# A change to a kernel

A Trainium2 kernel in Tile for eight cores. Each change is traced through the code before it is run; then its result is given, and at the end why.

## The reference

~~~python
import jax, jax.numpy as jnp
from jax import lax
import numpy as np
D_MODEL = 1024
BATCH = 1
SEQ = 512
DEPTH = 1
CHUNK = 64
POOL_WINDOWS = (2, 4, 8, 16)
POOL_GROUPS = len(POOL_WINDOWS)
D_POOL = D_MODEL // 2
POOL_GC = D_POOL // POOL_GROUPS
RWKV_HEAD = 64
D_RWKV = D_MODEL
RWKV_HEADS = D_RWKV // RWKV_HEAD
D_DECAY_LORA = 64
D_AAA_LORA = 64
D_GATE_LORA = 160
D_FF = 4 * D_MODEL
N_BRANCH = 2
D_SHIFTED = 3 * D_RWKV + D_DECAY_LORA + D_AAA_LORA + D_GATE_LORA
D_IN = D_POOL + D_SHIFTED + N_BRANCH * D_MODEL
SHIFT_SPLITS = (D_RWKV, 2 * D_RWKV, 3 * D_RWKV, 3 * D_RWKV + D_DECAY_LORA,
                3 * D_RWKV + D_DECAY_LORA + D_AAA_LORA)
ALPHA = (2 * DEPTH) ** 0.25
BETA = (8 * DEPTH) ** -0.25
LN_EPS = 1e-5
GN_EPS = 64e-5
kernel_name = "hybrid_pool_rwkv7_adaln_deepnorm"
def layer_norm(x, g, b, eps):
    xf = x.astype(jnp.float32)
    mu = jnp.mean(xf, axis=-1, keepdims=True)
    var = jnp.mean(jnp.square(xf - mu), axis=-1, keepdims=True)
    return (xf - mu) * lax.rsqrt(var + eps) * g.astype(jnp.float32) + b.astype(jnp.float32)
def token_shift(p):
    return jnp.pad(p, ((0, 0), (1, 0), (0, 0)))[:, :-1]
def multiscale_pool(u):
    b, s, _ = u.shape
    ug = u.astype(jnp.float32).reshape(b, s, POOL_GROUPS, POOL_GC)
    cs = jnp.cumsum(ug, axis=1)
    count = jnp.arange(1, s + 1, dtype=jnp.float32)
    outs = []
    for gi, w in enumerate(POOL_WINDOWS):
        cg = cs[:, :, gi]
        lag = jnp.pad(cg[:, : s - w], ((0, 0), (w, 0), (0, 0)))
        cnt = jnp.minimum(count, float(w))
        outs.append((cg - lag) / cnt[None, :, None] - ug[:, :, gi])
    return jnp.stack(outs, axis=2)
def pool_branch(u, pool_mix, pool_scale, w_up):
    b, s, _ = u.shape
    m = multiscale_pool(u)
    m = jnp.einsum('bsgc,gcd->bsgd', m, pool_mix.astype(jnp.float32)).reshape(b, s, D_POOL)
    m = (m * pool_scale.astype(jnp.float32)).astype(u.dtype)
    return m @ w_up
def wkv7_scan(r, decay, k, v, kk, a):
    b, s, h, n = r.shape
    def to_chunks(z):
        return jnp.moveaxis(z, 1, 0).reshape(s // CHUNK, CHUNK, b, h, n)
    seqs = tuple(to_chunks(z) for z in (r, decay, k, v, -kk, kk * a))
    def step(state, inp):
        r_t, w_t, k_t, v_t, a_t, b_t = inp
        sa = jnp.einsum('bhvk,bhk->bhv', state, a_t)
        state = (state * w_t[:, :, None, :] + sa[..., None] * b_t[:, :, None, :]
                 + v_t[..., None] * k_t[:, :, None, :])
        return state, jnp.einsum('bhvk,bhk->bhv', state, r_t)
    def chunk_step(state, chunk_inp):
        return lax.scan(step, state, chunk_inp)
    state0 = jnp.zeros((b, h, n, n), jnp.float32)
    _, out = lax.scan(chunk_step, state0, seqs)
    return jnp.moveaxis(out.reshape(s, b, h, n), 0, 1)
def rwkv7_branch(ps, mu, w0, w_decay_up, a0, w_aaa_up, w_gate_up, k_k, k_a, r_k, gn_g, gn_b, w_up):
    b, s, _ = ps.shape
    xs = ps + (token_shift(ps) - ps) * mu
    r, k, v, xw, xa, xg = jnp.split(xs, SHIFT_SPLITS, axis=-1)
    w = -jax.nn.softplus(-(w0 + jnp.tanh(xw) @ w_decay_up)) - 0.5
    decay = jnp.exp(-jnp.exp(w.astype(jnp.float32)))
    a = jax.nn.sigmoid(a0 + xa @ w_aaa_up)
    g = jax.nn.sigmoid(xg) @ w_gate_up
    def heads(z):
        return z.astype(jnp.float32).reshape(b, s, RWKV_HEADS, RWKV_HEAD)
    kk = heads(k * k_k)
    kk = kk / jnp.maximum(jnp.linalg.norm(kk, axis=-1, keepdims=True), 1e-12)
    k = k * (1 + (a - 1) * k_a)
    rh, kh, vh = heads(r), heads(k), heads(v)
    o = wkv7_scan(rh, heads(decay), kh, vh, kk, heads(a))
    o = layer_norm(o, gn_g.reshape(RWKV_HEADS, RWKV_HEAD), gn_b.reshape(RWKV_HEADS, RWKV_HEAD), GN_EPS)
    o = o + jnp.sum(rh * kh * r_k.astype(jnp.float32), axis=-1, keepdims=True) * vh
    o = (o.reshape(b, s, D_RWKV) * g.astype(jnp.float32)).astype(ps.dtype)
    return o @ w_up
def setup_float32(seed: int = 0) -> dict:
    key = jax.random.key(0)
    ks = jax.random.split(key, 28)
    L = DEPTH
    def nrm(k, shape, scale):
        return jax.random.normal(k, shape, jnp.float32) * scale
    return {
        "x": nrm(ks[0], (BATCH, SEQ, D_MODEL), 1.0),
        "c": nrm(ks[1], (BATCH, D_MODEL), 1.0),
        "w_ada": nrm(ks[2], (L, D_MODEL, 6 * D_MODEL), 0.5 * D_MODEL ** -0.5),
        "b_ada": nrm(ks[3], (L, 6 * D_MODEL), 0.02),
        "w_in": nrm(ks[4], (L, D_MODEL, D_IN), D_MODEL ** -0.5),
        "mu_shift": jax.random.uniform(ks[5], (L, D_SHIFTED), jnp.float32),
        "pool_mix": nrm(ks[6], (L, POOL_GROUPS, POOL_GC, POOL_GC), POOL_GC ** -0.5),
        "pool_scale": 1.0 + nrm(ks[7], (L, D_POOL), 0.1),
        "w_pool_up": nrm(ks[8], (L, D_POOL, D_MODEL), D_POOL ** -0.5),
        "w0": jax.random.uniform(ks[9], (L, D_RWKV), jnp.float32, -4.0, 1.0),
        "w_decay_up": nrm(ks[10], (L, D_DECAY_LORA, D_RWKV), 0.5 * D_DECAY_LORA ** -0.5),
        "a0": nrm(ks[11], (L, D_RWKV), 0.5),
        "w_aaa_up": nrm(ks[12], (L, D_AAA_LORA, D_RWKV), 0.5 * D_AAA_LORA ** -0.5),
        "w_gate_up": nrm(ks[13], (L, D_GATE_LORA, D_RWKV), D_GATE_LORA ** -0.5),
        "k_k": 0.85 + nrm(ks[14], (L, D_RWKV), 0.05),
        "k_a": 1.0 + nrm(ks[15], (L, D_RWKV), 0.05),
        "r_k": nrm(ks[16], (L, RWKV_HEADS, RWKV_HEAD), 0.1),
        "gn_g": 1.0 + nrm(ks[17], (L, D_RWKV), 0.05),
        "gn_b": nrm(ks[18], (L, D_RWKV), 0.02),
        "w_rwkv_up": nrm(ks[19], (L, D_RWKV, D_MODEL), D_RWKV ** -0.5),
        "w_out": nrm(ks[20], (L, D_MODEL, D_MODEL), BETA * D_MODEL ** -0.5),
        "ln1_g": 1.0 + nrm(ks[21], (L, D_MODEL), 0.05),
        "ln1_b": nrm(ks[22], (L, D_MODEL), 0.02),
        "w_ff1": nrm(ks[23], (L, D_MODEL, D_FF), D_MODEL ** -0.5),
        "w_ff2": nrm(ks[24], (L, D_FF, D_MODEL), BETA * D_FF ** -0.5),
        "ln2_g": 1.0 + nrm(ks[25], (L, D_MODEL), 0.05),
        "ln2_b": nrm(ks[26], (L, D_MODEL), 0.02),
    }
def reference_float32(x, c, w_ada, b_ada, w_in, mu_shift, pool_mix, pool_scale, w_pool_up, w0, w_decay_up,
              a0, w_aaa_up, w_gate_up, k_k, k_a, r_k, gn_g, gn_b, w_rwkv_up, w_out, ln1_g, ln1_b,
              w_ff1, w_ff2, ln2_g, ln2_b):
    cond = jax.nn.silu(c)
    for l in range(DEPTH):
        mod = (cond @ w_ada[l] + b_ada[l])[:, None, :]
        sh1, sc1, gt1, sh2, sc2, gt2 = jnp.split(mod, 6, axis=-1)
        h = x * (1 + sc1) + sh1
        p = h @ w_in[l]
        p_pool, p_rwkv, p_gate = jnp.split(p, (D_POOL, D_POOL + D_SHIFTED), axis=-1)
        y_pool = pool_branch(p_pool, pool_mix[l], pool_scale[l], w_pool_up[l])
        y_rwkv = rwkv7_branch(p_rwkv, mu_shift[l], w0[l], w_decay_up[l], a0[l], w_aaa_up[l],
                              w_gate_up[l], k_k[l], k_a[l], r_k[l], gn_g[l], gn_b[l], w_rwkv_up[l])
        g_pool, g_rwkv = jnp.split(jax.nn.sigmoid(p_gate), 2, axis=-1)
        mixed = (g_pool * y_pool + g_rwkv * y_rwkv) @ w_out[l]
        x = layer_norm(ALPHA * x + (1 + gt1) * mixed, ln1_g[l], ln1_b[l], LN_EPS).astype(x.dtype)
        h = x * (1 + sc2) + sh2
        f = jnp.square(jax.nn.relu(h @ w_ff1[l])) @ w_ff2[l]
        x = layer_norm(ALPHA * x + (1 + gt2) * f, ln2_g[l], ln2_b[l], LN_EPS).astype(x.dtype)
    return x
_drawn_inputs = setup_float32
def setup_float32(seed=0):
    import zlib
    import numpy as np
    out = dict(_drawn_inputs(seed))
    spreads = {}
    factors = {'w_decay_up': 5.059,
     'k_k': 8.0,
     'k_a': 5.424,
     'gn_g': 7.825,
     'gn_b': 28.394,
     'ln1_b': 2.713,
     'ln2_b': 2.806,
     'pool_scale': 3.348}
    for name, (base, spread) in spreads.items():
        noise = np.random.default_rng([zlib.crc32(name.encode()), seed]).standard_normal(out[name].shape)
        drawn = base * np.exp(spread * noise) if base else spread * noise
        out[name] = __import__('jax').numpy.asarray(drawn.astype(out[name].dtype))
    for name, factor in factors.items():
        out[name] = (out[name] * factor).astype(out[name].dtype)
    return out
def setup_inputs():
    return {k: jnp.asarray(v).astype(jnp.bfloat16) for k, v in setup_float32(0).items()}
def reference(**inputs):
    out = reference_float32(**{k: v.astype(jnp.float32) for k, v in inputs.items()})
    return jax.tree.map(lambda v: v.astype(jnp.bfloat16), out)
~~~

## The kernel

This version passes the check below. Parts that the changes do not touch are left out, as marked.

~~~python
import math
import numpy as np
import concourse.bass as bass
import concourse.tile as tile
from concourse import mybir
AF = mybir.ActivationFunctionType
ALU = mybir.AluOpType
BF = mybir.dt.bfloat16
F32 = mybir.dt.float32
AX = ("core_a", "core_b", "hbm")
GROUPS = [list(range(8))]
ALPHA = 2.0 ** 0.25
LN_EPS = 1e-5
GN_EPS = 64e-5
E05 = math.exp(-0.5)
NBIAS = 8
def input_shard_spec():
    return {
        "c": (None, AX),
        "w_ada": (None, AX, None),
        "w0": (None, AX), "a0": (None, AX), "k_k": (None, AX), "k_a": (None, AX),
        "r_k": (None, AX, None), "gn_g": (None, AX), "gn_b": (None, AX),
        "w_decay_up": (None, None, AX), "w_aaa_up": (None, None, AX), "w_gate_up": (None, None, AX),
        "w_ff1": (None, None, AX), "w_ff2": (None, AX, None),
    }
def _consts():
    i = np.arange(128)
    same_head = (i[:, None] // 64) == (i[None, :] // 64)
    ident = np.eye(128)
    ones_h = same_head.astype(np.float64)
    cen = ident - same_head / 64.0
    j64 = same_head / 64.0
    p = (i % 64)[:, None]
    f = np.arange(64)[None, :]
    blk = lambda n: (p // n) == (f // n)
    low = (f < p)
    up = (p < f)
    upi = (p <= f)
    d_ = low & blk(16)
    dT = up & blk(16)
    e1T = up & blk(32) & ~blk(16)
    e2T = up & ~blk(32)
    id2 = (p == f)
    cols = [ones_h, cen, j64, np.ones((128, 128)) / 1024.0]
    cols += [m.astype(np.float64) for m in (d_, dT, e1T, e2T, up, upi, id2)]
    return ident, np.concatenate(cols, axis=1)
def kernel(tc, ins, outs):
    nc = tc.nc
    import ml_dtypes
    bf16 = ml_dtypes.bfloat16
    ident_np, cb_np = _consts()
    t_ident = nc.inline_tensor(ident_np.astype(bf16), name="c_ident")
    t_cb = nc.inline_tensor(cb_np.astype(bf16), name="c_cb")
    sm = np.ones((128, 8, 64), np.float32)
    sm[:, :, 0] = 0.0
    inv = np.zeros((8, 4, 64), np.float32)
# ... lines 57 to 63 stand in the diff
        cnt = [0]
        stack = ExitStack()
        cur = [stack.enter_context(tc.sbuf_pool(name="phase_a", bufs=1))]
        def sb(shape, dt=BF, tag=None, bufs=1):
            cnt[0] += 1
            if tag:
                return cur[0].tile(shape, dt, name=f"t{cnt[0]}", tag=tag, bufs=bufs)
            return cur[0].tile(shape, dt, name=f"t{cnt[0]}")
        def kp(shape, dt=BF):
            cnt[0] += 1
            return keep.tile(shape, dt, name=f"k{cnt[0]}")
        def ps(shape, dt=F32):
            cnt[0] += 1
            return pp.tile(shape, dt, name=f"p{cnt[0]}", tag="ps", bufs=8)
        def const(val):
            t = kp([128, 1], F32)
            P_.memset(t[:], val)
            return t
        pid_s = SY.partition_id()
        pid_v = V.partition_id()
        def after(d, *gates):
            for g in gates:
                if g is not None:
                    tc.add_manual_dep(d.ins, g.ins.name, mybir.DependencyInfo(mybir.DependencyClass.Sync, mybir.DependencyReason.DATA), reason="load order")
            return d
# ... lines 89 to 149 stand in the diff
                d = after(SY.dma_start(**kw), gate, hist[-2])
                hist.append(d)
            for s in range(2):
                ld(out=wgt[:, s], in_=dcols(3872 + s * 1024))
            ld(out=wada2[:, 0:2048], in_=ins["w_ada"][0][:, 2048:4096])
            ld(out=wada2[:, 2048:4096], in_=ins["w_ada"][0][:, 4096:6144])
# ... lines 156 to 163 stand in the diff
                for h in range(4):
                    ld(out=w[:, h * 2:h * 2 + 2], in_=ins[nm][0][h * 256:(h + 1) * 256].rearrange("(k p) c -> p k c", p=128))
            for h in range(2):
                ld(out=wf1[:, h * 4:h * 4 + 4], in_=ins["w_ff1"][0][h * 512:(h + 1) * 512].rearrange("(k p) c -> p k c", p=128))
            for h in range(2):
                ld(out=wf2[:, h * 2:h * 2 + 2], in_=ins["w_ff2"][0][h * 256:(h + 1) * 256].rearrange("(k p) c -> p k c", p=128))
        ones_h, cen, j64, onesm = (cb[:, i * 128:(i + 1) * 128] for i in range(4))
        mD, mDT, mE1T, mE2T, mUP, mUPI, mID = (cb[:, 512 + i * 64:512 + (i + 1) * 64] for i in range(7))
        bc8 = lambda m: m.unsqueeze(1).to_broadcast([128, 8, 64])
        c05 = const(0.5)
        c_lneps = const(LN_EPS)
        c_gneps = const(GN_EPS)
        c_nb = const(1e-28 * 2.0 ** 30)
        c_15 = const(15.0 * math.log(2.0))
        smask = sb([128, 8, 64], F32)
        P_.memset(smask[:], 1.0)
        P_.memset(smask[:, :, 0:1], 0.0)
        def gather(dst, src, pattern, rearr=False):
            with tc.collective(replica_groups=GROUPS, shared_outs=[dst], sems=1) as cc:
                (r,) = cc.sems
                if rearr:
                    inc = cc.remote_dma_broadcast_einops(dst, src, remote_sem=r, rearrange=pattern)
# ... lines 186 to 195 stand in the diff
            p = ps([128, 512])
            for j in range(n):
                T_.matmul(p[:, j:j + 1], lhsT=w[:, j * 128:(j + 1) * 128], rhs=cond[:], start=True, stop=True)
            part = sb([128, n], F32)
            g = V.tensor_copy(part[:], p[:, 0:n])
            if n == 16:
                loads1(g)
            allp = sb([128, 8, n], F32)
            gather(allp[:], part[:], "R p f -> S p R f")
            tot = sb([128, n], F32)
            V.tensor_reduce(out=tot[:], in_=allp[:].rearrange("p r j -> p j r"), axis=mybir.AxisListType.X, op=ALU.add)
            return tot
        mod1 = modpart(wada, 16)
        ptr = ps([128, 128], BF)
        T_.transpose(ptr[:], prow[:], ident[:])
        pc = kp([128, 128], F32)
        V.tensor_copy(pc[:], ptr[:])
        col = lambda i: pc[:, i:i + 1]
        bada = lambda s: pc[:, 49 + 8 * s:49 + 8 * s + 8]
        sh1 = sb([128, 8], F32)
# ... lines 216 to 263 stand in the diff
        loa4 = loa[:].rearrange("p r (m t) -> p r m t", m=3)
# ... lines 265 to 271 stand in the diff
            t = sb([128, 513], F32, tag="f513", bufs=3)
            P_.memset(t[:, 0:1], 0.0)
            S_.activation(t[:, 1:513], p[:], AF.Copy, scale=col(i))
            o = sb([128, 512], dt)
            V.scalar_tensor_tensor(out=o[:], in0=p[:], scalar=omu[:, i:i + 1], in1=t[:, 0:512], op0=ALU.mult, op1=ALU.add)
            return o
        k0 = shifted(wk, 1)
        ksq = sb([128, 512])
        S_.activation(ksq[:], k0[:], AF.Square, scale=col(5))
        v0 = shifted(wv, 2)
        r0 = shifted(wr, 0)
        pz = ps([128, 512])
# ... lines 284 to 321 stand in the diff
        V.tensor_tensor(out=kkn[:], in0=kk[:], in1=rim[:], op=ALU.mult)
        at = sb([128, 512])
        V.tensor_tensor(out=at[:], in0=kkn[:], in1=E2[:].rearrange("p a b -> p (a b)"), op=ALU.mult)
        b_ = sb([128, 512])
        V.tensor_tensor(out=b_[:], in0=kkn[:], in1=am[:], op=ALU.mult)
        bt = sb([128, 512])
        V.tensor_tensor(out=bt[:], in0=b_[:], in1=E3[:], op=ALU.mult)
        kt = sb([128, 512])
        V.tensor_tensor(out=kt[:], in0=k2[:], in1=E3[:], op=ALU.mult)
        rt = sb([128, 512])
        V.tensor_tensor(out=rt[:], in0=r0[:], in1=E1[:], op=ALU.mult)
        HS = (slice(0, 64), slice(64, 128))
        cs = lambda c: slice(c * 64, c * 64 + 64)
        def pairs(terms, dt=F32):
            p = ps([128, 8, 64], dt)
            for c in range(8):
                for h in range(2):
                    for i, (l, r) in enumerate(terms):
                        T_.matmul(p[HS[h], c, :], lhsT=l(h, c), rhs=r(h, c), start=i == 0, stop=i == len(terms) - 1)
            return p
        ch_ = lambda t: (lambda h, c: t[HS[h], cs(c)])
        tm = lambda t: (lambda h, c: t[HS[h], c, :])
        idm = lambda h, c: ident[HS[h], HS[h]]
        def masked(p, m):
            o = sb([128, 8, 64])
            V.tensor_tensor(out=o[:], in0=p[:], in1=bc8(m), op=ALU.mult)
            return o
        def evac(p, eng, rot=True):
            o = sb([128, 8, 64], tag="ev", bufs=8) if rot else sb([128, 8, 64])
            if eng is S_:
                S_.copy(o[:], p[:])
            else:
                V.tensor_copy(o[:], p[:])
            return o
        abT = pairs([(ch_(bt), ch_(at))])
        DT = masked(abT, mDT)
        ab = pairs([(ch_(at), ch_(bt))])
        D = masked(ab, mD)
        E1T = masked(abT, mE1T)
        E2T = masked(abT, mE2T)
        FT = sb([128, 8, 64])
        P_.tensor_tensor(out=FT[:], in0=DT[:], in1=bc8(mID), op=ALU.add)
        akT = masked(pairs([(ch_(kt), ch_(at))]), mUP)
        def trans(src):
            p = ps([128, 8, 64], BF)
            for c in range(8):
                for h in range(2):
                    T_.transpose(p[HS[h], c, :], src[HS[h], cs(c)], ident[HS[h], HS[h]])
# ... lines 370 to 390 left out
        X2 = evac(pairs([(tm(E2T), tm(N2))]), V)
        MT = evac(pairs([(idm, tm(N2T)), (tm(X2), tm(N2T))]), V)
        rbT = masked(pairs([(ch_(bt), ch_(rt))]), mUPI)
        rkT = masked(pairs([(ch_(kt), ch_(rt))]), mUPI)
        WU = sb([128, 8, 128])
        for hf in range(2):
            p = ps([128, 4, 128])
            for c4 in range(4):
                c = hf * 4 + c4
                for h in range(2):
                    T_.matmul(p[HS[h], c4, :], lhsT=MT[HS[h], c, :], rhs=Z[HS[h], c, :], start=True, stop=True)
            if hf:
                S_.copy(WU[:, 4:8, :], p[:])
            else:
                V.tensor_copy(WU[:, 0:4, :], p[:])
        W1 = lambda h, c: WU[HS[h], c, 0:64]
        U0 = lambda h, c: WU[HS[h], c, 64:128]
        Gm = evac(pairs([(idm, idm), (W1, tm(btt))]), V, False)
        pH = pairs([(tm(btt), U0), (tm(ktt), tm(vt))])
        Hh = sb([128, 8, 64], F32)
        V.tensor_tensor(out=Hh[:], in0=pH[:], in1=PT[:].to_broadcast([128, 8, 64]), op=ALU.mult)
        QT = evac(pairs([(idm, ch_(rt)), (W1, tm(rbT))]), S_, False)
        Sst = sb([128, 8, 64])
        V.tensor_copy(Sst[:, 1, :], Hh[:, 0, :])
        po = ps([128, 8, 64])
        pch = ps([128, 8, 64])
        for c in range(8):
            if 1 <= c < 7:
                for h in range(2):
                    T_.matmul(pch[HS[h], c, :], lhsT=Gm[HS[h], c, :], rhs=Sst[HS[h], c, :], start=True, stop=True)
                V.scalar_tensor_tensor(out=Sst[:, c + 1, :], in0=pch[:, c, :], scalar=PT[:, c, :], in1=Hh[:, c, :], op0=ALU.mult, op1=ALU.add)
            for h in range(2):
                T_.matmul(po[HS[h], c, :], lhsT=U0(h, c), rhs=rbT[HS[h], c, :], start=True, stop=False)
# ... lines 424 to 436 stand in the diff
        T_.matmul(pb[:], lhsT=rkm[:], rhs=rk[:], start=True, stop=True)
# ... lines 438 to 444 stand in the diff
        T_.matmul(pc_o[:], lhsT=cen, rhs=osb[:], start=True, stop=True)
        osq = sb([128, 512])
        S_.square(osq[:], pc_o[:])
        pvar = ps([128, 512])
        T_.matmul(pvar[:], lhsT=j64, rhs=osq[:], start=True, stop=True)
# ... lines 450 to 456 stand in the diff
        V.tensor_tensor(out=y2[:], in0=pc_o[:], in1=y1[:], op=ALU.mult)
        of = kp([128, 8, 64])
        V.tensor_tensor(out=of[:].rearrange("p a b -> p (a b)"), in0=y2[:], in1=bb[:], op=ALU.add)
        oa = kp([128, 8, 64])
        gsd = sb([128, 8, 2, 64])
        for s in range(2):
            p = proj(wgt[:, s])
            V.tensor_copy(gsd[:, :, s, :], p[:].rearrange("p (a b) -> p a b", b=64))
        gal = kp([128, 8, 128])
        gather(gal[:], gsd[:].rearrange("p a s t -> p a (s t)"), "R p S f -> S p R f", rearr=True)
        ppo = ps([128, 4, 80])
        for g in range(4):
            for k in range(8):
                T_.matmul(ppo[:, g, :], lhsT=wpool[:, k, g * 128:(g + 1) * 128], rhs=hown[:, k, :], start=k == 0, stop=k == 7)
        u = sb([128, 4, 80], F32)
        S_.copy(u[:], ppo[:])
        s2 = sb([128, 4, 80], F32)
        P_.tensor_tensor(out=s2[:, :, 1:80], in0=u[:, :, 1:80], in1=u[:, :, 0:79], op=ALU.add)
        s4 = sb([128, 4, 80], F32)
        P_.tensor_tensor(out=s4[:, 1:4, 3:80], in0=s2[:, 1:4, 3:80], in1=s2[:, 1:4, 1:78], op=ALU.add)
        s8 = sb([128, 4, 80], F32)
        P_.tensor_tensor(out=s8[:, 2:4, 7:80], in0=s4[:, 2:4, 7:80], in1=s4[:, 2:4, 3:76], op=ALU.add)
        s16 = sb([128, 4, 80], F32)
        P_.tensor_tensor(out=s16[:, 3, 15:80], in0=s8[:, 3, 15:80], in1=s8[:, 3, 7:72], op=ALU.add)
        ms = sb([128, 4, 64], F32)
        for g, t in enumerate((s2, s4, s8, s16)):
            P_.tensor_tensor(out=ms[:, g, :], in0=t[:, g, 16:80], in1=invc[:, g, :], op=ALU.mult)
        mm = sb([128, 4, 64])
        P_.tensor_tensor(out=mm[:], in0=ms[:], in1=u[:, :, 16:80], op=ALU.subtract)
        pmx = ps([128, 4, 64])
        for g in range(4):
# ... lines 488 to 502 stand in the diff
        mb2 = kp([128, 32], F32)
        V.tensor_tensor(out=mb2[:], in0=mod2[:], in1=pc[:, 65:97], op=ALU.add)
        g1p = kp([128, 32], F32)
        V.tensor_scalar(out=g1p[:], in0=mb2[:], scalar1=1.0, scalar2=None, op0=ALU.add)
        gt1 = g1p[:, 0:8]
        sh2 = mb2[:, 8:16]
# ... lines 509 to 524 stand in the diff
        cur[0] = stack.enter_context(tc.sbuf_pool(name="phase_b", bufs=1, reuse_waits="tile"))
        pyr = ps([128, 8, 64])
        for b in range(8):
            for r in range(8):
                T_.matmul(pyr[:, b, :], lhsT=wru[:, r, b * 128:(b + 1) * 128], rhs=oa[:, r, :], start=r == 0, stop=r == 7)
        yr = sb([128, 8, 64])
        V.tensor_tensor(out=yr[:], in0=pyr[:], in1=sg[:, :, 1, :], op=ALU.mult)
        mi = sb([128, 8, 64])
        V.tensor_tensor(out=mi[:], in0=yr[:], in1=yp[:], op=ALU.add)
        pmo = ps([128, 8, 64])
        for b in range(8):
            for r in range(8):
                T_.matmul(pmo[:, b, :], lhsT=wout[:, r, b * 128:(b + 1) * 128], rhs=mi[:, r, :], start=r == 0, stop=r == 7)
        bcf = lambda a: a.unsqueeze(2).to_broadcast([128, 8, 64])
        bcs = lambda a: a.unsqueeze(1).to_broadcast([128, 8, 64])
        def resid_norm(pin, gate, res):
            t1 = sb([128, 8, 64], F32)
            V.tensor_tensor(out=t1[:], in0=pin[:], in1=bcf(gate), op=ALU.mult)
            xb = sb([128, 8, 64])
            V.tensor_tensor(out=xb[:], in0=t1[:], in1=res[:], op=ALU.add)
            sq = sb([128, 8, 64])
            S_.square(sq[:], xb[:])
            pst = ps([128, 2, 64])
            for b in range(8):
                T_.matmul(pst[:, 0, :], lhsT=onesm, rhs=xb[:, b, :], start=b == 0, stop=b == 7)
            for b in range(8):
                T_.matmul(pst[:, 1, :], lhsT=onesm, rhs=sq[:, b, :], start=b == 0, stop=b == 7)
            mu = sb([128, 64])
            V.tensor_copy(mu[:], pst[:, 0, :])
            m2 = sb([128, 64], F32)
            V.tensor_tensor(out=m2[:], in0=pst[:, 0, :], in1=mu[:], op=ALU.mult)
            var = sb([128, 64], F32)
            V.tensor_tensor(out=var[:], in0=pst[:, 1, :], in1=m2[:], op=ALU.subtract)
            lv = sb([128, 64], F32)
            S_.activation(lv[:], var[:], AF.Ln, bias=c_lneps[:])
            rs = sb([128, 64])
            S_.activation(rs[:], lv[:], AF.Exp, scale=-0.5)
            xc = sb([128, 8, 64])
            V.tensor_tensor(out=xc[:], in0=xb[:], in1=bcs(mu[:]), op=ALU.subtract)
            xn = sb([128, 8, 64])
            V.tensor_tensor(out=xn[:], in0=xc[:], in1=bcs(rs[:]), op=ALU.mult)
            return xn
        def affine(xn, a, b, dt=BF):
            t = sb([128, 8, 64])
            V.tensor_tensor(out=t[:], in0=xn[:], in1=bcf(a), op=ALU.mult)
            o = sb([128, 8, 64], dt)
            V.tensor_tensor(out=o[:], in0=t[:], in1=bcf(b), op=ALU.add)
            return o
        xn1 = resid_norm(pmo, gt1, xo)
        h2 = affine(xn1, A2[:], B2b[:])
# ... lines 575 to 581 stand in the diff
        for m in range(4):
            p = ps([128, 512])
            for k in range(8):
                T_.matmul(p[:], lhsT=wf1[:, k, m * 128:(m + 1) * 128], rhs=h2a4[:, :, k, :], start=k == 0, stop=k == 7)
            rl = sb([128, 512])
            S_.activation(rl[:], p[:], AF.Relu)
            V.tensor_tensor(out=hf1[:, m, :], in0=rl[:], in1=rl[:], op=ALU.mult)
        fs = sb([128, 8, 8, 64])
        for b in range(8):
            p = ps([128, 512])
            for m in range(4):
                T_.matmul(p[:], lhsT=wf2[:, m, b * 128:(b + 1) * 128], rhs=hf1[:, m, :], start=m == 0, stop=m == 3)
            if b % 2:
                S_.copy(fs[:, :, b, :], p[:].rearrange("p (a t) -> p a t", t=64))
            else:
                V.tensor_copy(fs[:, :, b, :], p[:].rearrange("p (a t) -> p a t", t=64))
        fr = sb([128, 8, 512])
        gather(fr[:], fs[:].rearrange("p s b t -> p s (b t)"), "R p S f -> S p R f", rearr=True)
        pf = ps([128, 8, 64])
# ... lines 601 to 607 stand in the diff
        yt = sb([64, 1024])
        V.tensor_copy(yt[:, 0:512], pyo[:, 0:512])
        S_.copy(yt[:, 512:1024], pyo[:, 512:1024])
        ya = sb([64, 8, 1024])
        gather(ya[:], yt[:], "R p f -> S p R f")
        SY.dma_start(out=outs[0][0].rearrange("(r p) c -> p r c", p=64), in_=ya[:])
        stack.close()
~~~

## The check

Each version is built for the chip and then run in the instruction-level simulator with its race detector on. The run must end, and the outputs must be finite and agree with the reference within bounds. A version can fail by a data race, a semaphore race, a deadlock, NaN or inf, wrong values, a read of memory that it has not written, or a refusal by the build. The simulator fills memory that was never written with NaN and refuses most reads of bytes that still belong to an earlier tile. Tile gives a tile its slot at its first write; tiles of one tag take their slots in the order in which the code first writes them, while other ready work may be reordered; a deadlock over slots is found when the kernel is built. The race detector takes semaphore waits and drains, with what follows from them, as order. Queue order serves between TensorE's matmuls and transposes, except in the row-tile case below; on another engine it does not order a compute instruction's write after an earlier compute instruction's read, whatever the distance. It also counts as data races, when nothing orders them, two engines on one PSUM bank and 32-partition quadrant, reads included; two matmuls from different row tiles of one tiling mode into one bank and quadrant; and two Pool instructions in which different Q7 cores both read or both write the same 16 partitions, the cores being counted from each operand's start partition. A wait on an engine's compute instruction covers its earlier compute instructions. Most reads of SBUF or PSUM bytes last written under another tensor's name are refused, padding included.

## Change 1, to the kernel above

~~~diff
--- before.py
+++ after.py
@@ -57,7 +57,8 @@
     for r in range(8):
         for g, w in enumerate((2, 4, 8, 16)):
             inv[r, g] = 1.0 / np.minimum(np.arange(64) + r * 64 + 1, w)
-    t_inv = nc.inline_tensor(inv.reshape(8, 256), name="c_inv")
+    inv = np.concatenate([inv.reshape(8, 256), (np.arange(8) > 0).astype(np.float32)[:, None]], axis=1)
+    t_inv = nc.inline_tensor(inv, name="c_inv")
     V, S_, P_, T_, SY = nc.vector, nc.scalar, nc.gpsimd, nc.tensor, nc.sync
     from contextlib import ExitStack
     with tc.sbuf_pool(name="keep", bufs=1) as keep, tc.psum_pool(name="ps", bufs=1) as pp:
@@ -89,61 +90,71 @@
         cT = sb([128, 1])
         SY.dma_start(out=cT[:], in_=ins["c"][0].rearrange("(p o) -> p o", o=1))
         wada = sb([128, 2048])
-        SY.dma_start(out=wada[:], in_=ins["w_ada"][0][:, 0:2048])
+        S_.dma_start(out=wada[:], in_=ins["w_ada"][0][:, 0:2048])
         ident = kp([128, 128])
         S_.dma_start(out=ident[:], in_=t_ident[:, :])
+        prow = sb([128, 128])
+        prow2 = sb([128, 128])
+        P_.memset(prow[:], 0.0)
+        P_.memset(prow2[:], 0.0)
+        v1 = lambda n, k: ins[n][0].rearrange("(a c) -> a c", a=k)
+        x_own = sb([64, 1024])
+        SY.dma_start(out=x_own[:], in_=ins["x"][0][bass.ds(pid_s * 64, 64), :])
+        x_halo = sb([16, 1024])
+        SY.dma_start(out=x_halo[:], in_=ins["x"][0][bass.ds((pid_s * 64 + 496) % 512, 16), :])
         x_sb = sb([128, 4, 1024], tag="xw")
-        for a in range(4):
-            (S_ if a % 2 == 0 else SY).dma_start(out=x_sb[:, a], in_=ins["x"][0][a * 128:(a + 1) * 128])
-        prow = sb([128, 128])
-        P_.memset(prow[:], 0.0)
-        v1 = lambda n, k: ins[n][0].rearrange("(a c) -> a c", a=k)
+        xr = ins["x"][0].rearrange("(a p) c -> p a c", p=128)
+        SY.dma_start(out=x_sb[:, 0:2], in_=xr[:, 0:2])
+        SY.dma_start(out=x_sb[:, 2:4], in_=xr[:, 2:4])
         P_.dma_start(out=prow[49:97, :], in_=v1("b_ada", 48))
         P_.dma_start(out=prow[10:12, :], in_=ins["mu_shift"][0][3072:3328].rearrange("(a c) -> a c", a=2))
         P_.dma_start(out=prow[12:13, 0:32], in_=ins["mu_shift"][0:1, 3328:3360])
-        for s in range(3):
-            SY.dma_start(out=prow[s:s + 1, :], in_=ins["mu_shift"][0:1, bass.ds(pid_s * 128 + s * 1024, 128)])
-        for row, nm in ((3, "w0"), (4, "a0"), (5, "k_k"), (6, "k_a"), (8, "gn_g"), (9, "gn_b")):
-            S_.dma_start(out=prow[row:row + 1, :], in_=v1(nm, 1))
-        P_.dma_start(out=prow[7:8, :], in_=ins["r_k"].rearrange("o h n -> o (h n)"))
-        P_.dma_start(out=prow[13:17, :], in_=v1("pool_scale", 4))
-        P_.dma_start(out=prow[17:25, :], in_=v1("ln1_g", 8))
-        P_.dma_start(out=prow[25:33, :], in_=v1("ln1_b", 8))
-        P_.dma_start(out=prow[33:41, :], in_=v1("ln2_g", 8))
-        P_.dma_start(out=prow[41:49, :], in_=v1("ln2_b", 8))
+        for row, nm in ((3, "w0"), (4, "a0"), (5, "k_k"), (6, "k_a")):
+            P_.dma_start(out=prow[row:row + 1, :], in_=v1(nm, 1))
+        mu3 = ins["mu_shift"][0][0:3072].rearrange("(s c) -> s c", s=3)
+        SY.dma_start(out=prow[0:3, :], in_=mu3[:, bass.ds(pid_s * 128, 128)])
         win = ins["w_in"][0]
         wcols = lambda st, n: win[:, st:st + n].rearrange("(k p) c -> p k c", p=128)
         dcols = lambda st: win[:, bass.ds(pid_s * 128 + st, 128)].rearrange("(k p) c -> p k c", p=128)
-        wlo = sb([128, 8, 288])
+        wlo = sb([128, 8, 384])
+        P_.memset(wlo[:, :, 288:384], 0.0)
         wk = sb([128, 8, 128])
         wda = sb([128, 128])
         wr = sb([128, 8, 128])
         wv = sb([128, 8, 128])
         cb = kp([128, 512 + 7 * 64])
         wg = sb([128, 2, 128])
-        invc = sb([128, 4, 64], F32)
+        invc_ = sb([128, 257], F32)
+        invc = invc_[:, 0:256].rearrange("p (a b) -> p a b", a=4)
+        hm = invc_[:, 256:257]
         wgt = sb([128, 2, 8, 128])
         wpool = sb([128, 8, 512])
         pmix = sb([128, 4, 128])
         wpu = sb([128, 4, 1024])
-        x_own = sb([64, 1024])
         wada2 = sb([128, 4096], tag="xw")
         wru = kp([128, 8, 1024])
         wout = kp([128, 8, 1024])
         wf1 = kp([128, 8, 512])
         wf2 = kp([128, 4, 1024])
+        SY.dma_start(out=invc_[:], in_=t_inv[bass.ds(pid_s, 1), :].to_broadcast([128, 257]))
+        SY.dma_start(out=cb[:], in_=t_cb[:, :])
         def loads1(gate):
             def ld(**kw):
                 return after(SY.dma_start(**kw), gate)
-            ld(out=wlo[:], in_=wcols(3584, 288))
+            ld(out=wlo[:, :, 0:288], in_=wcols(3584, 288))
             ld(out=wk[:], in_=dcols(512 + 1024))
-            ld(out=cb[:], in_=t_cb[:, :])
             ld(out=wda[0:64, :], in_=ins["w_decay_up"][0])
             ld(out=wda[64:128, :], in_=ins["w_aaa_up"][0])
             ld(out=wv[:], in_=dcols(512 + 2048))
             ld(out=wr[:], in_=dcols(512))
             ld(out=wg[:, 0, :], in_=ins["w_gate_up"][0][0:128])
             ld(out=wg[0:32, 1, :], in_=ins["w_gate_up"][0][128:160])
+            for row, nm in ((8, "gn_g"), (9, "gn_b")):
+                ld(out=prow2[row:row + 1, :], in_=v1(nm, 1))
+            ld(out=prow2[7:8, :], in_=ins["r_k"].rearrange("o h n -> o (h n)"))
+            ld(out=prow2[13:17, :], in_=v1("pool_scale", 4))
+            for row, nm in ((17, "ln1_g"), (25, "ln1_b"), (33, "ln2_g"), (41, "ln2_b")):
+                ld(out=prow2[row:row + 8, :], in_=v1(nm, 8))
         def loads2(gate):
             hist = [None, None]
             def ld(**kw):
@@ -156,8 +167,6 @@
             for h in range(2):
                 ld(out=wpool[:, h * 4:h * 4 + 4], in_=win[h * 512:(h + 1) * 512, 0:512].rearrange("(k p) c -> p k c", p=128))
             ld(out=pmix[:], in_=ins["pool_mix"][0].rearrange("g c d -> c g d"))
-            ld(out=invc[:].rearrange("p a b -> p (a b)"), in_=t_inv[bass.ds(pid_s, 1), :].to_broadcast([128, 256]))
-            ld(out=x_own[:], in_=ins["x"][0][bass.ds(pid_s * 64, 64), :])
             for h in range(2):
                 ld(out=wpu[:, h * 2:h * 2 + 2], in_=ins["w_pool_up"][0][h * 256:(h + 1) * 256].rearrange("(k p) c -> p k c", p=128))
             for w, nm in ((wru, "w_rwkv_up"), (wout, "w_out")):
@@ -186,10 +195,9 @@
                 else:
                     inc = cc.remote_dma_broadcast_einops(dst, src, remote_sem=r, repeat=pattern)
                 cc.wait_inc(r, inc, acquire=[dst])
-        ct = sb([128, 1], F32)
-        S_.activation(ct[:], cT[:], AF.Tanh, scale=0.5)
+        S_.preload_act_table_set("sigmoid_and_others")
         ch = sb([128, 1], F32)
-        V.tensor_scalar(out=ch[:], in0=ct[:], scalar1=0.5, scalar2=0.5, op0=ALU.mult, op1=ALU.add)
+        S_.activation(ch[:], cT[:], AF.Sigmoid)
         cond = sb([128, 1])
         V.tensor_tensor(out=cond[:], in0=ch[:], in1=cT[:], op=ALU.mult)
         def modpart(w, n):
@@ -216,48 +224,54 @@
         V.tensor_tensor(out=sh1[:], in0=mod1[:, 0:8], in1=bada(0), op=ALU.add)
         sc1 = sb([128, 8], F32)
         V.scalar_tensor_tensor(out=sc1[:], in0=mod1[:, 8:16], scalar=1.0, in1=bada(1), op0=ALU.add, op1=ALU.add)
-        hT = sb([128, 8, 528])
-        P_.memset(hT[:, :, 0:16], 0.0)
+        pxo = ps([128, 8, 64], BF)
+        pxh = ps([128, 8, 16], BF)
+        for b in range(8):
+            T_.transpose(pxo[:, b, :], x_own[:, b * 128:(b + 1) * 128], ident[0:64, 0:64])
+            T_.transpose(pxh[:, b, :], x_halo[:, b * 128:(b + 1) * 128], ident[0:16, 0:16])
+        hown = sb([128, 8, 80])
+        hh = sb([128, 8, 16])
+        bc16 = lambda a: a.unsqueeze(2).to_broadcast([128, 8, 16])
+        V.tensor_tensor(out=hh[:], in0=pxh[:], in1=bc16(sc1[:]), op=ALU.mult)
+        V.tensor_tensor(out=hh[:], in0=hh[:], in1=bc16(sh1[:]), op=ALU.add)
+        for b in range(8):
+            if b < 3:
+                S_.activation(hown[:, b, 16:80], pxo[:, b, :], AF.Identity, bias=sh1[:, b:b + 1], scale=sc1[:, b:b + 1])
+            else:
+                V.tensor_scalar(out=hown[:, b, 16:80], in0=pxo[:, b, :], scalar1=sc1[:, b:b + 1], scalar2=sh1[:, b:b + 1], op0=ALU.mult, op1=ALU.add)
+        V.tensor_scalar(out=hown[:, :, 0:16], in0=hh[:], scalar1=hm, scalar2=None, op0=ALU.mult)
+        xo = kp([128, 8, 64])
+        S_.activation(xo[:], pxo[:], AF.Copy, scale=ALPHA)
+        hT = sb([128, 8, 512])
         for pr in range(4):
             pt = ps([128, 2, 512], BF)
-            for q in range(2):
-                cbk = pr * 2 + q
-                for a in range(4):
+            for a in range(4):
+                for q in range(2):
+                    cbk = pr * 2 + q
                     T_.transpose(pt[:, q, a * 128:(a + 1) * 128], x_sb[:, a, cbk * 128:(cbk + 1) * 128], ident[:])
             for q in range(2):
                 cbk = pr * 2 + q
-                if q == 0:
-                    S_.activation(hT[:, cbk, 16:528], pt[:, q, :], AF.Identity, bias=sh1[:, cbk:cbk + 1], scale=sc1[:, cbk:cbk + 1])
+                if cbk in (1, 4, 7):
+                    S_.activation(hT[:, cbk, :], pt[:, q, :], AF.Identity, bias=sh1[:, cbk:cbk + 1], scale=sc1[:, cbk:cbk + 1])
                 else:
-                    V.tensor_scalar(out=hT[:, cbk, 16:528], in0=pt[:, q, :], scalar1=sc1[:, cbk:cbk + 1], scalar2=sh1[:, cbk:cbk + 1], op0=ALU.mult, op1=ALU.add)
-        hown = sb([128, 8, 80])
-        V.tensor_copy(hown[:], hT[:, :, bass.ds(pid_v * 64, 80)])
+                    V.tensor_scalar(out=hT[:, cbk, :], in0=pt[:, q, :], scalar1=sc1[:, cbk:cbk + 1], scalar2=sh1[:, cbk:cbk + 1], op0=ALU.mult, op1=ALU.add)
         omu = sb([128, 16], F32)
         V.tensor_scalar(out=omu[:], in0=pc[:, 0:16], scalar1=-1.0, scalar2=1.0, op0=ALU.mult, op1=ALU.add)
-        hw0 = sb([128, 2], F32)
-        V.tensor_scalar(out=hw0[:], in0=pc[:, 3:5], scalar1=0.5, scalar2=None, op0=ALU.mult)
-        hka = sb([128, 1], F32)
-        V.tensor_scalar(out=hka[:], in0=col(6), scalar1=0.5, scalar2=None, op0=ALU.mult)
         oka = sb([128, 1], F32)
-        V.tensor_scalar(out=oka[:], in0=col(6), scalar1=-0.5, scalar2=1.0, op0=ALU.mult, op1=ALU.add)
-        rkm = sb([128, 128])
-        V.tensor_scalar(out=rkm[:], in0=ones_h, scalar1=col(7), scalar2=None, op0=ALU.mult)
+        V.tensor_scalar(out=oka[:], in0=col(6), scalar1=-1.0, scalar2=1.0, op0=ALU.mult, op1=ALU.add)
         pl = ps([128, 3, 80])
-        for m, (st, n) in enumerate(((0, 128), (128, 128), (256, 32))):
+        for m in range(3):
             for k in range(8):
-                T_.matmul(pl[0:n, m, :], lhsT=wlo[:, k, st:st + n], rhs=hown[:, k, :], start=k == 0, stop=k == 7)
+                T_.matmul(pl[:, m, :], lhsT=wlo[:, k, m * 128:(m + 1) * 128], rhs=hown[:, k, :], start=k == 0, stop=k == 7)
         lo = sb([128, 3, 64])
-        P_.memset(lo[:, 2, :], 0.0)
         lt = sb([128, 3, 64], F32)
-        lx = sb([128, 3, 64], F32)
-        for m, n in enumerate((128, 128, 32)):
-            S_.activation(lt[0:n, m, :], pl[0:n, m, 15:79], AF.Copy, scale=pc[0:n, 10 + m:11 + m])
-            V.scalar_tensor_tensor(out=lx[0:n, m, :], in0=pl[0:n, m, 16:80], scalar=omu[0:n, 10 + m:11 + m], in1=lt[0:n, m, :], op0=ALU.mult, op1=ALU.add)
+        lx = sb([128, 3, 64])
+        for m in range(3):
+            S_.activation(lt[:, m, :], pl[:, m, 15:79], AF.Copy, scale=col(10 + m))
+            V.scalar_tensor_tensor(out=lx[:, m, :], in0=pl[:, m, 16:80], scalar=omu[:, 10 + m:11 + m], in1=lt[:, m, :], op0=ALU.mult, op1=ALU.add)
         S_.activation(lo[0:64, 0, :], lx[0:64, 0, :], AF.Tanh)
         V.tensor_copy(lo[64:128, 0, :], lx[64:128, 0, :])
-        for m, n in ((1, 128), (2, 32)):
-            S_.activation(lt[0:n, m, :], lx[0:n, m, :], AF.Tanh, scale=0.5)
-            g_lo = V.tensor_scalar(out=lo[0:n, m, :], in0=lt[0:n, m, :], scalar1=0.5, scalar2=0.5, op0=ALU.mult, op1=ALU.add)
+        g_lo = S_.activation(lo[:, 1:3, :], lx[:, 1:3, :], AF.Sigmoid)
         loads2(g_lo)
         loa = sb([128, 8, 192])
         gather(loa[:], lo[:].rearrange("p a b -> p (a b)"), "R p f -> S p R f")
@@ -265,7 +279,7 @@
         def proj(w):
             p = ps([128, 512])
             for k in range(8):
-                T_.matmul(p[:], lhsT=w[:, k, :], rhs=hT[:, k, 16:528], start=k == 0, stop=k == 7)
+                T_.matmul(p[:], lhsT=w[:, k, :], rhs=hT[:, k, :], start=k == 0, stop=k == 7)
             return p
         def shifted(w, i, dt=BF):
             p = proj(w)
@@ -284,38 +298,38 @@
         T_.matmul(pz[:], lhsT=wda[0:64, :], rhs=loa4[0:64, :, 0, :], start=True, stop=True)
         pa = ps([128, 512])
         T_.matmul(pa[:], lhsT=wda[64:128, :], rhs=loa4[64:128, :, 0, :], start=True, stop=True)
-        tz = sb([128, 513], F32, tag="f513", bufs=3)[:, 0:512]
-        S_.activation(tz, pz[:], AF.Tanh, bias=hw0[:, 0:1], scale=0.5)
-        ta = sb([128, 512])
-        S_.activation(ta[:], pa[:], AF.Tanh, bias=hw0[:, 1:2], scale=0.5)
-        ld = sb([128, 513], F32, tag="f513", bufs=3)[:, 0:512]
-        V.tensor_scalar(out=ld, in0=tz, scalar1=-0.5 * E05, scalar2=-0.5 * E05, op0=ALU.mult, op1=ALU.add)
+        sgz = sb([128, 513], F32, tag="f513", bufs=3)[:, 0:512]
+        S_.activation(sgz, pz[:], AF.Sigmoid, bias=col(3))
+        sa = sb([128, 512])
+        S_.activation(sa[:], pa[:], AF.Sigmoid, bias=col(4))
+        tl = tc.keep_in_program_order(S_.preload_act_table_set("natural_log_exp_and_others"))
         L = sb([128, 8, 64], F32)
         Lf = L[:].rearrange("p a b -> p (a b)")
-        V.tensor_tensor_scan(out=Lf, data0=smask[:].rearrange("p a b -> p (a b)"), data1=ld, initial=0.0, op0=ALU.mult, op1=ALU.add)
+        V.tensor_tensor_scan(out=Lf, data0=smask[:].rearrange("p a b -> p (a b)"), data1=sgz, initial=0.0, op0=ALU.mult, op1=ALU.add)
         pn = ps([128, 512])
         T_.matmul(pn[:], lhsT=ones_h, rhs=ksq[:], start=True, stop=True)
         lnn = sb([128, 513], F32, tag="f513", bufs=3)[:, 0:512]
-        S_.activation(lnn, pn[:], AF.Ln, bias=c_nb[:], scale=2.0 ** 30)
-        rinv = sb([128, 512])
-        S_.activation(rinv[:], lnn, AF.Exp, bias=c_15[:], scale=-0.5)
-        E1 = sb([128, 512])
-        S_.activation(E1[:], Lf, AF.Exp)
-        E3 = sb([128, 512])
-        S_.activation(E3[:], Lf, AF.Exp, scale=-1.0)
-        E2 = sb([128, 8, 64])
-        P_.memset(E2[:, :, 0:1], 1.0)
-        S_.activation(E2[:, :, 1:64], L[:, :, 0:63], AF.Exp)
-        PT = sb([128, 8, 1], F32)
-        S_.activation(PT[:], L[:, :, 63:64], AF.Exp)
+        with tc.issue_after(tl.ins):
+            S_.activation(lnn, pn[:], AF.Ln, bias=c_nb[:], scale=2.0 ** 30)
+            rinv = sb([128, 512])
+            S_.activation(rinv[:], lnn, AF.Exp, bias=c_15[:], scale=-0.5)
+            E1 = sb([128, 512])
+            S_.activation(E1[:], Lf, AF.Exp, scale=-E05)
+            E3 = sb([128, 512])
+            S_.activation(E3[:], Lf, AF.Exp, scale=E05)
+            E2 = sb([128, 8, 64])
+            P_.memset(E2[:, :, 0:1], 1.0)
+            S_.activation(E2[:, :, 1:64], L[:, :, 0:63], AF.Exp, scale=-E05)
+            PT = sb([128, 8, 1], F32)
+            S_.activation(PT[:], L[:, :, 63:64], AF.Exp, scale=-E05)
         kk = sb([128, 512])
         V.tensor_scalar(out=kk[:], in0=k0[:], scalar1=col(5), scalar2=None, op0=ALU.mult)
         km = sb([128, 512])
-        V.tensor_scalar(out=km[:], in0=ta[:], scalar1=hka[:], scalar2=oka[:], op0=ALU.mult, op1=ALU.add)
+        V.tensor_scalar(out=km[:], in0=sa[:], scalar1=col(6), scalar2=oka[:], op0=ALU.mult, op1=ALU.add)
         k2 = sb([128, 512])
         V.tensor_tensor(out=k2[:], in0=k0[:], in1=km[:], op=ALU.mult)
         am = sb([128, 512])
-        V.tensor_scalar(out=am[:], in0=ta[:], scalar1=-0.5, scalar2=-0.5, op0=ALU.mult, op1=ALU.add)
+        P_.tensor_scalar(out=am[:], in0=sa[:], scalar1=-1.0, scalar2=None, op0=ALU.mult)
         rim = sb([128, 512])
         V.tensor_scalar(out=rim[:], in0=rinv[:], scalar1=1e12, scalar2=None, op0=ALU.min)
         kkn = sb([128, 512])
@@ -424,13 +438,20 @@
                 T_.matmul(po[HS[h], c, :], lhsT=vt[HS[h], c, :], rhs=rkT[HS[h], c, :], start=False, stop=c == 0)
                 if c:
                     T_.matmul(po[HS[h], c, :], lhsT=Sst[HS[h], c, :], rhs=QT[HS[h], c, :], start=False, stop=True)
+        ptr2 = ps([128, 128], BF)
+        T_.transpose(ptr2[:], prow2[:], ident[:])
+        pc2 = kp([128, 64], F32)
+        V.tensor_copy(pc2[:], ptr2[:, 0:64])
+        col2 = lambda i: pc2[:, i:i + 1]
+        rkm = sb([128, 128])
+        V.tensor_scalar(out=rkm[:], in0=ones_h, scalar1=col2(7), scalar2=None, op0=ALU.mult)
         pg = ps([128, 512])
         T_.matmul(pg[:], lhsT=wg[:, 0, :], rhs=loa4[:, :, 1, :], start=True, stop=False)
         T_.matmul(pg[:], lhsT=wg[0:32, 1, :], rhs=loa4[0:32, :, 2, :], start=False, stop=True)
         gs = sb([128, 512])
         S_.copy(gs[:], pg[:])
         gg = sb([128, 512])
-        V.tensor_scalar(out=gg[:], in0=gs[:], scalar1=col(8), scalar2=None, op0=ALU.mult)
+        V.tensor_scalar(out=gg[:], in0=gs[:], scalar1=col2(8), scalar2=None, op0=ALU.mult)
         rk = sb([128, 512])
         V.tensor_tensor(out=rk[:], in0=r0[:], in1=k2[:], op=ALU.mult)
         pb = ps([128, 512])
@@ -438,7 +459,7 @@
         bv = sb([128, 512])
         V.tensor_tensor(out=bv[:], in0=pb[:], in1=v0[:], op=ALU.mult)
         bb = sb([128, 512])
-        V.scalar_tensor_tensor(out=bb[:], in0=bv[:], scalar=col(9), in1=gs[:], op0=ALU.add, op1=ALU.mult)
+        V.scalar_tensor_tensor(out=bb[:], in0=bv[:], scalar=col2(9), in1=gs[:], op0=ALU.add, op1=ALU.mult)
         osb = sb([128, 512])
         S_.copy(osb[:], po[:].rearrange("p a b -> p (a b)"))
         pc_o = ps([128, 512])
@@ -450,7 +471,7 @@
         lnv = sb([128, 513], F32, tag="f513", bufs=3)[:, 0:512]
         S_.activation(lnv, pvar[:], AF.Ln, bias=c_gneps[:])
         rst = sb([128, 512])
-        S_.activation(rst[:], lnv, AF.Exp, scale=-0.5)
+        g_rst = S_.activation(rst[:], lnv, AF.Exp, scale=-0.5)
         y1 = sb([128, 512])
         V.tensor_tensor(out=y1[:], in0=rst[:], in1=gg[:], op=ALU.mult)
         y2 = sb([128, 512])
@@ -488,15 +509,15 @@
             T_.matmul(pmx[:, g, :], lhsT=pmix[:, g, :], rhs=mm[:, g, :], start=True, stop=True)
         mp = sb([128, 4, 64])
         for g in range(4):
-            V.tensor_scalar(out=mp[:, g, :], in0=pmx[:, g, :], scalar1=col(13 + g), scalar2=None, op0=ALU.mult)
+            V.tensor_scalar(out=mp[:, g, :], in0=pmx[:, g, :], scalar1=col2(13 + g), scalar2=None, op0=ALU.mult)
         pyp = ps([128, 8, 64])
         for b in range(8):
             for g in range(4):
                 T_.matmul(pyp[:, b, :], lhsT=wpu[:, g, b * 128:(b + 1) * 128], rhs=mp[:, g, :], start=g == 0, stop=g == 3)
-        tg = sb([128, 8, 2, 64])
-        S_.activation(tg[:].rearrange("p a s t -> p (a s t)"), gal[:].rearrange("p a f -> p (a f)"), AF.Tanh, scale=0.5)
         sg = kp([128, 8, 2, 64])
-        V.tensor_scalar(out=sg[:].rearrange("p a s t -> p (a s t)"), in0=tg[:].rearrange("p a s t -> p (a s t)"), scalar1=0.5, scalar2=0.5, op0=ALU.mult, op1=ALU.add)
+        with tc.issue_after(g_rst.ins):
+            S_.activation(sg[:].rearrange("p a s t -> p (a s t)"), gal[:].rearrange("p a f -> p (a f)"), AF.Sigmoid)
+        tl2 = tc.keep_in_program_order(S_.preload_act_table_set("natural_log_exp_and_others"))
         yp = kp([128, 8, 64])
         V.tensor_tensor(out=yp[:], in0=pyp[:], in1=sg[:, :, 0, :], op=ALU.mult)
         mod2 = modpart(wada2, 32)
@@ -509,16 +530,11 @@
         sc2 = g1p[:, 16:24]
         gt2 = g1p[:, 24:32]
         A2 = kp([128, 8], F32)
-        V.tensor_tensor(out=A2[:], in0=pc[:, 17:25], in1=sc2, op=ALU.mult)
+        V.tensor_tensor(out=A2[:], in0=pc2[:, 17:25], in1=sc2, op=ALU.mult)
         B2 = kp([128, 8], F32)
-        V.tensor_tensor(out=B2[:], in0=pc[:, 25:33], in1=sc2, op=ALU.mult)
+        V.tensor_tensor(out=B2[:], in0=pc2[:, 25:33], in1=sc2, op=ALU.mult)
         B2b = kp([128, 8], F32)
         V.tensor_tensor(out=B2b[:], in0=B2[:], in1=sh2, op=ALU.add)
-        pxo = ps([128, 8, 64], BF)
-        for b in range(8):
-            T_.transpose(pxo[:, b, :], x_own[:, b * 128:(b + 1) * 128], ident[0:64, 0:64])
-        xo = kp([128, 8, 64], F32)
-        S_.activation(xo[:], pxo[:], AF.Copy, scale=ALPHA)
         gather(oa[:], of[:], "R p S f -> S p R f", rearr=True)
         stack.close()
         stack = ExitStack()
@@ -575,7 +591,7 @@
         h2a = sb([128, 8, 512])
         gather(h2a[:], h2[:].rearrange("p a b -> p (a b)"), "R p f -> S p R f")
         h2a4 = h2a[:].rearrange("p r (k t) -> p r k t", k=8)
-        x1 = affine(xn1, pc[:, 17:25], pc[:, 25:33], F32)
+        x1 = affine(xn1, pc2[:, 17:25], pc2[:, 25:33], F32)
         res2 = sb([128, 8, 64], F32)
         V.tensor_scalar(out=res2[:], in0=x1[:], scalar1=ALPHA, scalar2=None, op0=ALU.mult)
         hf1 = sb([128, 4, 512])
@@ -601,7 +617,7 @@
         for r in range(8):
             T_.matmul(pf[:].rearrange("p a b -> p (a b)"), lhsT=ident[:], rhs=fr[:, r, :], start=r == 0, stop=r == 7)
         xn2 = resid_norm(pf, gt2, res2)
-        yo = affine(xn2, pc[:, 33:41], pc[:, 41:49])
+        yo = affine(xn2, pc2[:, 33:41], pc2[:, 41:49])
         pyo = ps([64, 1024], BF)
         for b in range(8):
             T_.transpose(pyo[:, b * 128:(b + 1) * 128], yo[:, b, :], ident[:])
~~~

### Trace

1. The diff in order.
 - `t_inv` becomes [8,257], with a 0/1 column.
 - `wada` moves to the ACT queue. `prow2` is added. `x_own` is loaded early, and `x_halo` [16,1024] is new, at row `(pid_s * 64 + 496) % 512`. `x_sb` comes in two DMAs, and the `mu_shift` rows in one.
 - `wlo` widens to 384 columns, with a memset. `invc_` holds `invc` and `hm`. `cb` is loaded early.
 - `loads1` gains the `prow2` rows. `loads2` loses `invc` and `x_own`.
 - The condition path uses Sigmoid.
 - `hown` is built from `pxo` and `pxh`. `xo` is early and bf16. `hT` is [128,8,512].
 - The LoRA part runs all 128 rows with Sigmoid.
 - Decay, `sa`, `km` and `am` change form. Table preloads and order edges appear.
 - `ptr2`/`pc2` feed the late parameters. `tg` is removed.

2. Halo rows: core 0 gives (0+496)%512 = 496, rows 496..511; core 1 gives 560%512 = 48, rows 48..63; core 4 gives 752%512 = 240, rows 240..255; core 7 gives 944%512 = 432, rows 432..447. Each is the 16 rows before 64·pid, and none passes row 512. Whether the builder's range of a `%` expression is tight enough for its own bounds check is not shown; the actual values are inside.

3. Does core 0 still see a zero halo? `(np.arange(8) > 0)` gives 0 for row 0. `invc_` is broadcast to 128 partitions and `hm` is column 256. `hown[:, :, 0:16] = hh * hm` is finite times 0 on core 0, the zero that the memset of the old `hT` supplied. Other cores multiply by 1. `hown[:, b, 16:80]` is written for b = 0..2 by ACT and for 3..7 by Vector, so all 8x80 columns exist before `pl`. `sc1` already contains the 1, from `scalar=1.0`.

4. Transposes: `x_own[:, b*128:...]` is [64,128] to [128,64] with a 64x64 identity; `x_halo` is [16,128] to [128,16]. Every input starts at partition 0. `pxo` takes 1024 bytes and `pxh` 256, each in its own bank as separate tiles, so the concurrent row-tile rule is not met within one bank. `pxo` is read by ACT (b<3, `xo`) and Vector (b>=3). Could these collide? The Trainium skill's PSUM page counts even two reads on one bank and quadrant as a collision. Tile serializes same-bank pairs of two engines within a tensor, which closes it.

5. `wlo`: the DMA writes columns 0:288 and the memset 288:384, eight blocks each, so all 384 are written and the bytes are disjoint. m=2 reads 256:384; outputs 32..127 are 0. `prow[12, 32:128]` is 0 from the memset, so `lt` is 0, `omu` is 1 and `lx` is 0 there. Sigmoid gives 0.5 in `lo[32:128, 2]`, where zeros stood before. The printed consumers are `loa4[0:32, :, 2, :]`, `loa4[:, :, 1, :]` and `loa4[.., 0, :]`, so the 0.5 is never used.

6. Parameter rows: `prow` keeps 0:3 (mu), 3..6, 10..12 and 49..96. Remaining `pc` reads are 0:16 for `omu`, columns 0..6 and 10..12, `bada` 49..64 and 65:97. `omu` columns 7..9 and 13..15 become 1 and are unread. `prow2` holds 7, 8, 9, 13..16, 17..24, 25..32, 33..40 and 41..48, all below 64, so `pc2` of 64 columns covers them. Both tiles are fully zeroed by Pool first, so the transposes read written bytes. All uses of 7, 8, 9, 13+g and 17..48 in the printed lines move to `col2`/`pc2`. Lines 370 to 390 are left out and were not changed.

7. Arithmetic. The reference's log decay is -exp(-0.5)·sigmoid(z). `sgz` is the sigmoid, `L` its per-chunk sum, and the scales are -E05, +E05, -E05 and -E05 for `E1`, `E3`, `E2` and `PT`. Signs match the old `ld`, which was -E05·sigmoid. `km` = sa·k_a + (1 - k_a), with `oka` now -1·k_a + 1. `am` = -sa equals the old -0.5·ta - 0.5. `cond` = sigmoid(c)·c is silu. `sg` is the direct sigmoid. `xo` in bf16 is added into `xb`, itself bf16, so its rounding is of the same size as one already present.

8. Pool additions: the `am` tensor_scalar and the memsets touch SBUF only, as Pool requires. Their operands start at partition 0, so core k handles the same 16 partitions in all of them, and no two cores share a partition group.

9. Activation functions and tables. Sigmoid and Tanh share a set on the skill's ScalarE page; Ln and Exp share `natural_log_exp_and_others`. The page warns that a function missing from the active set gives a wrong result without a fault. Could a preload leave the wrong set active? The page also says that the back end puts a load before each activation that needs one, so a preload does not leave the wrong set active for it. The `issue_after(tl.ins)` edges hold the Ln and Exp group behind the load, and `sg` behind `g_rst`, which limits switching.

10. Can those edges close a cycle? `tl` follows `sgz` and `sa` in program order; the ACT instructions in its block come later, and the memset of `E2` is on Pool, so it gets no edge. `g_rst` precedes `sg` in the code and needs only `pvar`, from the recurrence. `pyp` holds a slot until `sg`, but `pvar` is first written earlier, so it already has its slot.

11. Slots. Tag `f513`, 3 buffers: t(k0), t(v0), t(r0), `sgz`, `lnn`, `lnv`. `sgz` takes the slot t(k0) leaves, `lnn` that of t(v0), `lnv` that of t(r0); each is released by a Vector read that depends on nothing later. PSUM tag of 8: during setup `pxo` and `pxh` plus four `pt` come to 6, all drained by ACT and Vector without a later tile. After the recurrence `po`, `pch`, `ptr2`, `pg` and `pb` are at most 5. Tag `xw`: `wada2` (8192 bytes) waits for the transposes of `x_sb` (8192 bytes); those wait on no `loads2` DMA. No cycle.

12. Space per partition: `wlo` +1536, `x_halo` +2048, `prow2`, `hh` and `pc2` +256 each; `tg` -2048, `xo` -1024, `lx` -384, `hT` -256. Growth is about 0.6 KiB.

13. Gates: the `prow2` loads wait on `g`, and `ptr2` reads them through tracked dependencies. `g_lo` is now an ACT instruction and still has `.ins`. Gathers keep their number and order, so their semaphore use does not change.

14. Forecast: no certain fault follows. The riskiest new access is the wrapped halo read, closed by step 2's rows and by `hm` on core 0; what is left open is the builder's treatment of `%` and of the new ordering helpers. A pass is expected.

Verdict before the run: it passes the check (chance of passing: 80 in 100).

### Result

The version passed the check.

## Why change 1 passed

A near version gave wrong values:

~~~text
AssertionError: relative error 6.733688e-01 > 2e-2
assert 0.6733688202863335 < 0.02
~~~

From that version to this one:

~~~diff
--- before.py
+++ after.py
@@ -258,6 +258,4 @@
         omu = sb([128, 16], F32)
         V.tensor_scalar(out=omu[:], in0=pc[:, 0:16], scalar1=-1.0, scalar2=1.0, op0=ALU.mult, op1=ALU.add)
-        nkk = sb([128, 1], F32)
-        V.tensor_scalar(out=nkk[:], in0=col(5), scalar1=-1.0, scalar2=None, op0=ALU.mult)
         oka = sb([128, 1], F32)
         V.tensor_scalar(out=oka[:], in0=col(6), scalar1=-1.0, scalar2=1.0, op0=ALU.mult, op1=ALU.add)
@@ -326,9 +324,11 @@
             S_.activation(PT[:], L[:, :, 63:64], AF.Exp, scale=-E05)
         kk = sb([128, 512])
-        V.tensor_scalar(out=kk[:], in0=k0[:], scalar1=nkk[:], scalar2=None, op0=ALU.mult)
+        V.tensor_scalar(out=kk[:], in0=k0[:], scalar1=col(5), scalar2=None, op0=ALU.mult)
         km = sb([128, 512])
         V.tensor_scalar(out=km[:], in0=sa[:], scalar1=col(6), scalar2=oka[:], op0=ALU.mult, op1=ALU.add)
         k2 = sb([128, 512])
         V.tensor_tensor(out=k2[:], in0=k0[:], in1=km[:], op=ALU.mult)
+        am = sb([128, 512])
+        P_.tensor_scalar(out=am[:], in0=sa[:], scalar1=-1.0, scalar2=None, op0=ALU.mult)
         rim = sb([128, 512])
         V.tensor_scalar(out=rim[:], in0=rinv[:], scalar1=1e12, scalar2=None, op0=ALU.min)
@@ -338,5 +338,5 @@
         V.tensor_tensor(out=at[:], in0=kkn[:], in1=E2[:].rearrange("p a b -> p (a b)"), op=ALU.mult)
         b_ = sb([128, 512])
-        V.tensor_tensor(out=b_[:], in0=kkn[:], in1=sa[:], op=ALU.mult)
+        V.tensor_tensor(out=b_[:], in0=kkn[:], in1=am[:], op=ALU.mult)
         bt = sb([128, 512])
         V.tensor_tensor(out=bt[:], in0=b_[:], in1=E3[:], op=ALU.mult)
~~~

The place where this version could most easily have broken is the sign inside the recurrence. The reference passes `-kk` and `kk * a` to the scan, and the state receives their product, so exactly one minus must survive.

Here `kk` is `k0` times `col(5)`, with no minus. `at` is `kkn` times `E2`, so it carries no minus either. The one minus comes from `P_.tensor_scalar(out=am[:], in0=sa[:], scalar1=-1.0, ...)`, which reaches `b_` through `in1=am[:]`. Both factors are negated against the reference, and their product is right. The line replaces `-0.5 * ta - 0.5`, and with `ta` the tanh of half the argument that equals minus the sigmoid.

In the near version `scalar1=nkk[:]` negated `kk`, and with it `kkn`. `at` then matched the reference, but `b_`, formed as `kkn` times `sa`, was minus `kk * a`. The minus stood in both factors and cancelled, so the state had `kk kk a` added where it should be subtracted. Every value stays finite and every access ordered, so only the comparison reports it: relative error 0.673 against 0.02. The rule is the reference's own formula, from the code. The three hunks differ in nothing but this sign arrangement.

The trace in hindsight. The forecast was right. Step 7 decided the place that the near version broke: "`am` = -sa equals the old -0.5·ta - 0.5" holds. It closed the sign by equality with the passing form and did not carry it through `at` and `b_` to the reference's product. 

The result settles the doubt of steps 2 and 14 for the build and simulator: `%` in the row index, `issue_after`, `keep_in_program_order` and the preloads were all accepted. Step 6 left lines 370 to 390 aside as left out, and step 10's slot argument rested on the stated slot rule; the pass agrees with both. Behaviour on a chip: not run.

To carry over. When a minus moves between factors that are both built from one tensor, as `at` and `b_` are from `kkn`, multiply the signs through to the product in the reference; a minus put on the shared tensor enters both and cancels.
